# A change to a kernel

A Trainium2 kernel in raw Bass. Each change is traced through the code before it is run; then its result is given, and at the end why.

## The inputs

From the reference program:

~~~python
D_MODEL = 1024
BATCH = 1
SEQ = 256
DEPTH = 2
DEC_BATCH = 8
DEC_SEQ = 4
PAST_LEN = 2048
PAGE_SIZE = 128
D_MIX = D_MODEL
D_A = D_MIX // 4
D_B = D_MIX // 4
D_C = D_MIX // 4
D_D = D_MIX - D_A - D_B - D_C
CONV_A_W = 31
CONV_C_W = 3
CHUNK = 128
N_HEADS_B = 4
HD_B = D_B // N_HEADS_B
POOL_WINDOWS = (2, 4, 8, 16)
N_POOL_GROUPS = 4
POOL_GC = D_D // N_POOL_GROUPS
POOL_PAST = 15
D_IN = 2 * D_A + 2 * D_B + 3 * D_C + D_D
SPLIT_POINTS = (D_A, 2 * D_A, 2 * D_A + D_B, 2 * D_A + 2 * D_B, 2 * D_A + 2 * D_B + D_C,
                2 * D_A + 2 * D_B + 2 * D_C, 2 * D_A + 2 * D_B + 3 * D_C)
D_FF = (7 * D_MODEL) // 2
N_EXPERTS = 8
TOP_K = 2
MOE_BLOCK = 128
N_DENSE = (DEPTH + 1) // 2
N_MOE = DEPTH // 2
ALPHA = (2.0 * DEPTH) ** 0.25
BETA = (8.0 * DEPTH) ** -0.25
LN_EPS = 1e-5
kernel_name = "hymba_conv_gmlp_pool_deepnorm_decode"
~~~

The reference program's inputs, by name, type and shape:

~~~text
x_prompt: float32 [1, 256, 1024]
x_sample: float32 [8, 4, 1024]
state_conv_a: float32 [2, 8, 30, 256]
state_conv_c: float32 [2, 8, 2, 256]
state_pool_d: float32 [2, 8, 15, 256]
ln_in_g: float32 [1024]
ln_in_b: float32 [1024]
w_in: float32 [2, 1024, 2048]
conv_a_w: float32 [2, 31, 256]
conv_a_b: float32 [2, 256]
ln_a_g: float32 [2, 256]
ln_a_b: float32 [2, 256]
ln_v_g: float32 [2, 256]
ln_v_b: float32 [2, 256]
w_s: float32 [2, 4, 128, 128]
b_s: float32 [2, 4, 128]
conv_c_w: float32 [2, 3, 256]
w_pool: float32 [2, 4, 64, 64]
pool_scale: float32 [2, 256]
w_out: float32 [2, 1024, 1024]
ln_mix_g: float32 [2, 1024]
ln_mix_b: float32 [2, 1024]
w_ff_gate: float32 [1, 1024, 3584]
w_ff_up: float32 [1, 1024, 3584]
w_ff_down: float32 [1, 3584, 1024]
w_router: float32 [1, 1024, 8]
w_e_gate: float32 [1, 8, 1024, 3584]
w_e_up: float32 [1, 8, 1024, 3584]
w_e_down: float32 [1, 8, 3584, 1024]
ln_ffn_g: float32 [2, 1024]
ln_ffn_b: float32 [2, 1024]
~~~

## The kernel

This version passes the check below. Parts that the changes do not touch are left out, as marked.

~~~python
from contextlib import ExitStack
import numpy as np
import concourse.bass as bass
from concourse import mybir
ALU = mybir.AluOpType
ACT = mybir.ActivationFunctionType
AX_X = mybir.AxisListType.X
F32 = mybir.dt.float32
F32R = mybir.dt.float32r
I32 = mybir.dt.int32
P = 128
DEPTH, D_MODEL, SEQ, DEC_BATCH, DEC_SEQ = 2, 1024, 256, 8, 4
N_SAMPLE = DEC_BATCH * DEC_SEQ
TOKENS = SEQ + N_SAMPLE
KB = D_MODEL // P
MB = 2
TAPS_A, TAPS_C, POOL_PAST = 31, 3, 15
PAST_A, PAST_C = TAPS_A - 1, TAPS_C - 1
HEADS, CHUNK = 4, 128
D_FF, N_EXPERTS = 3584, 8
# ... lines 21 to 23 left out
TT = 3
TC = TOKENS + 2
XW = 304
TILE_ROWS = [P, P, TOKENS - 2 * P]
SLOTS = 6
SPLIT = 3
FPC = 2
CH = KB * FPC * P
# ... lines 32 to 37 left out
W = 128
# ... lines 39 to 44 left out
LEN_C = PAST_C + SEQ + DEC_BATCH * (PAST_C + DEC_SEQ)
# ... lines 46 to 50 left out
VEC_ALL = 2 * KB + DEPTH * VEC_LAYER
# ... lines 52 to 54 left out
Z_BLOCKS = [2, 3, 0, 1, 6, 7, 4, 5, 14, 15, 12, 13, 8, 9, 10, 11]
# ... lines 56 to 58 left out
LNS = ["in", "v0", "a0", "mix0", "ffn0", "v1", "a1", "mix1", "ffn1"]
# ... lines 60 to 63 left out
def vec_at(name, layer=None):
    if layer is None:
        return {"ln_in_g": 0, "ln_in_b": KB}[name]
    at = 2 * KB + layer * VEC_LAYER
    for n, size in VEC:
        if n == name:
            return at
        at += size
    raise KeyError(name)
def cst_at(name):
    at = 0
# ... lines 75 to 79 left out
def build(nc, t_in, t_out):
    ctx = ExitStack()
    with ctx:
        def sb(name, shape, dt=F32):
            return ctx.enter_context(nc.sbuf_tensor(name, shape, dt))
        def sem(name):
            return ctx.enter_context(nc.semaphore(name))
        ring = [sb(f"ring{i}", [P, CH]) for i in range(SLOTS)]
        w_hi = [sb(f"w_hi{i}", [P, CH], F32R) for i in range(SPLIT)]
        w_lo = [sb(f"w_lo{i}", [P, CH], F32R) for i in range(SPLIT)]
        x_hi = sb("x_hi", [P, KB, XW], F32R)
        x_lo = sb("x_lo", [P, KB, XW], F32R)
# ... lines 92 to 106 left out
        vec = sb("vec", [P, VEC_ALL])
        cst = sb("cst", [P, CST_ALL])
        ones = sb("ones", [P, P])
# ... lines 110 to 113 left out
        bs = sb("bs", [P, DEPTH, MB, TOKENS])
# ... lines 115 to 117 left out
        w_router = sb("w_router", [P, KB, N_EXPERTS])
# ... lines 119 to 123 left out
        rstd_tok = sb("rstd_tok", [P, TT])
        minus_half = sb("minus_half", [P, TT])
        table = sb("table", [1, 1 + MAX_EXTRA], I32)
        bank = [ctx.enter_context(nc.psum_tensor(f"bank{i}", [P, 512], F32)) for i in range(8)]
        def part(buf, at, *dims):
            n = int(np.prod(dims))
            v = buf[:, at:at + n]
            if len(dims) == 2:
                v = v.rearrange("p (a b) -> p a b", a=dims[0])
            if len(dims) == 3:
                v = v.rearrange("p (a b c) -> p a b c", a=dims[0], b=dims[1])
            return v, at + n
        at = 0
        acc_a_w, at = part(work, at, MB, TC)
        sig_w, at = part(work, at, MB, TC)
        gv_w, at = part(work, at, MB, TC)
        gu_w, at = part(work, at, MB, TC)
        cc_w, at = part(work, at, MB, TC)
        acc_a, sig, gv, gu, cc = (v[:, :, 0:TOKENS] for v in (acc_a_w, sig_w, gv_w, gu_w, cc_w))
        vn, at = part(work, at, MB, TOKENS)
        sq_s, at = part(work, at, MB, TOKENS)
        acc_c, at = part(work, at, MB, LEN_C)
        sum_a, at = part(work, at, MB, LEN_D)
        sum_b, at = part(work, at, MB, LEN_D)
        v_tok, at = part(work, at, TT, MB * P)
# ... lines 149 to 155 left out
        sq_l = y
        diag_l, _ = part(ybuf, 0, TT, P)
# ... lines 158 to 164 left out
        r_sum_ffn, _ = part(ybuf, sum_at, TOKENS)
# ... lines 166 to 168 left out
        at = 0
        gate_e, at = part(work, at, 2, GC)
        sel_w, _ = part(bs[:, :, :, :].rearrange("p l b t -> p (l b t)"), 0, TT, W)
# ... lines 172 to 177 left out
        h_tok_hi = over_work("h_tok_hi", [P, TT, D_MODEL])
        h_tok_lo = over_work("h_tok_lo", [P, TT, D_MODEL])
        sel = over_work("sel", [P, TT, 2 * W])
        at = 0
# ... lines 182 to 186 left out
        y_lo = [nc.alloc_sbuf_tensor_at(f"y_lo{e}", [P, KB, W], F32R, offset=o + 4 * KB * W)
                for e, o in enumerate((ext_at, h_at))]
        scat = [scat, nc.alloc_sbuf_tensor_at("scat1", [P, TOKENS], F32R, offset=-(-pool_at // 128) * 128)]
        odd_hi = nc.alloc_sbuf_tensor_at("odd_hi", [P, GB * W], F32R, offset=odd_at)
# ... lines 191 to 196 stand in the diff
        logit, at = part(ybuf, at, TT, N_EXPERTS)
        logit_t, at = part(ybuf, at, TOKENS)
        key, at = part(ybuf, at, TT, N_EXPERTS)
        hot1, at = part(ybuf, at, TT, N_EXPERTS)
        hot2, at = part(ybuf, at, TT, N_EXPERTS)
        chosen, at = part(ybuf, at, TT, N_EXPERTS)
        cand_pos, at = part(ybuf, at, TT, CAND)
        cand_gate, at = part(ybuf, at, TT, CAND)
        col, at = part(ybuf, at, 8, TT)
        counts, at = part(ybuf, at, N_EXPERTS)
        is_extra, at = part(ybuf, at, CAND)
        extra_rank, at = part(ybuf, at, CAND)
        picked, at = part(ybuf, at, MAX_EXTRA, CAND)
        tmp, at = part(ybuf, at, max(MAX_EXTRA, CAND) * CAND)
        tab_f, at = part(ybuf, at, 1 + MAX_EXTRA)
# ... lines 212 to 216 left out
        ident = const("ident")
        before = const("before")
        ring_in = [sem(f"ring_in{i}") for i in range(SLOTS)]
        x_in = [sem("x_in0"), sem("x_in1")]
        vec_in, cst_in, par_in = sem("vec_in"), sem("cst_in"), sem("par_in")
        w_pool_in = sem("w_pool_in")
        past_a, past_c, past_d = sem("past_a"), sem("past_c"), sem("past_d")
        ones_ready, setup = sem("ones_ready"), sem("setup")
        pool_set = sem("pool_set")
# ... lines 226 to 231 stand in the diff
        bias_hi, bias_lo, gate_scaled, up_scaled = sem("bias_hi"), sem("bias_lo"), sem("gate_scaled"), sem("up_scaled")
        conv_a, conv_c = sem("conv_a"), sem("conv_c")
        v_turned, v_tok_act = sem("v_turned"), sem("v_tok_act")
        mixed_b, b_sum, y_b = sem("mixed_b"), sem("b_sum"), sem("y_b")
        pool_sum, pooled, mapped_d, y_d = sem("pool_sum"), sem("pooled"), sem("mapped_d"), sem("y_d")
        w_out_done, ramp_done, wide_done = sem("w_out_done"), sem("ramp_done"), sem("wide_done")
        proj_ready, r_ready, r_summed = sem("proj_ready"), sem("r_ready"), sem("r_summed")
        gate_ready, up_ready, silu_done, act_done = (sem("gate_ready"), sem("up_ready"),
# ... lines 240 to 245 stand in the diff
        route, exp_done, chosen_ready, pos_ready = (sem("route"), sem("exp_done"),
                                                    sem("chosen_ready"), sem("pos_ready"))
        table_ready, chosen_top = sem("table_ready"), sem("chosen_top")
        chunk_done = sem("chunk_done")
        act_hi_done, act_lo_done = sem("act_hi_done"), sem("act_lo_done")
        in_hi_done, in_lo_done = sem("in_hi_done"), sem("in_lo_done")
        prods, summed_s = sem("prods"), sem("summed_s")
        hi_done, lo_done = sem("hi_done"), sem("lo_done")
# ... lines 254 to 270 left out
        for layer in range(DEPTH):
# ... lines 272 to 291 left out
        def cut_no(c):
            return c - sum(w < c for w in whole)
# ... lines 294 to 313 left out
        def in_cuts(stage):
            return KB * ["in", "mix0", "ffn0"].index(stage)
        D_ORDER = [0, 6, 7, 4, 5, 2, 3, 1]
        DEFERRED_BIAS = [vec_at("ln_in_b"), vec_at("ln_mix_b", 0), vec_at("ln_ffn_b", 0)]
        MEAN_BANK = {n: 0 if n == "ffn1" else 7 if n[0] == "a" else 6 for n in LNS}
        TURNS = [(0, 0), (1, 0), (0, 1), (1, 1), (2, 0), (2, 1)]
        block = ctx.enter_context(nc.Block())
        @block.sync
        def _(sp):
# ... lines 323 to 337 left out
            def load_item(i, expert):
                for p, (kind, g, half) in enumerate(item_chunks):
# ... lines 340 to 342 left out
                    sp.wait_ge(lo_done, i * CPI + CUT0 + p - SLOTS + 1)
# ... lines 344 to 359 left out
            for q in range(4):
                sp.wait_ge(ln_out, OUT_AT["ffn1"] + 2 * (q + 1))
                sp.dma_start(y_out[:, 2 * q:2 * q + 2, :], h[:, 2 * q:2 * q + 2, :]).then_inc(st_y, 16)
            sp.wait_ge(st_y, 64)
# ... lines 364 to 383 stand in the diff
                    pe.wait_ge(sq_summed, (KB - 2) * (DEFERRED.index(name) + 1))
                for b in (0, KB - 1) if name in DEFERRED else range(nb):
                    pe.wait_ge(ln_sq, LN_AT[name] + b + 1)
# ... lines 387 to 392 stand in the diff
                for t in range(TT):
                    rows = TILE_ROWS[t]
                    last = mm(bank[7][:, t * P:t * P + rows], rstd_tok[0:rows, t:t + 1].broadcast_to([rows, P]),
                              ident[0:rows, 0:rows], start=True, stop=True)
                last.then_inc(ln_spread, 1)
                yield
            def w_parts(out, c, at, hi, lo, first, last):
                slot = cut_no(c) % SPLIT
                w1, w2 = w_hi[slot][:, at:at + P], w_lo[slot][:, at:at + P]
# ... lines 402 to 432 stand in the diff
                pe.wait_ge(bias_lo, DEFERRED.index("ffn0") + 1)
                for k in range(KB):
                    if k == 6:
                        next(norm)
                    pe.wait_ge(in_lo_done, in_cuts("ffn0") + k + 1)
                    for n in range(n_first):
                        last = w_parts(bank[n][:, 0:TC], c0 + n // FPC, k * FPC * P + Z_BLOCKS[n] % FPC * P,
                                       x_hi[:, k, 0:TC], x_lo[:, k, 0:TC], k == 0, k == KB - 1)
                        if k == KB - 1:
# ... lines 442 to 447 stand in the diff
                    pe.wait_ge(z_scaled, 16 * layer + n - 6 + 1)
                at = Z_BLOCKS[n] % FPC * P
                for k in range(KB):
                    last = w_parts(bank[n % 6][:, 0:TC], c0 + n // FPC, k * FPC * P + at, x_hi[:, k, 0:TC],
                                   x_lo[:, k, 0:TC], k == 0, k == KB - 1)
                last.then_inc(z_ready, 1)
            def mixer(layer, c0, norm):
# ... lines 455 to 493 left out
                for b in range(MB):
                    for half in range(2):
                        head, lo = 2 * b + half, 64 * half
# ... lines 497 to 503 left out
                def project(d, j):
                    c = c1 + j
                    for kk in range(FPC):
                        k = Y_ORDER[j * FPC + kk]
                        at = kk * D_MODEL + d * P
                        last = mm(bank[(6 + d) % 8][:, 0:TOKENS], ring[c % SLOTS][:, at:at + P], y[:, k, :],
                                  start=(j == 0 and kk == 0), stop=(j == KB // FPC - 1 and kk == FPC - 1),
                                  skip_group_check=True)
# ... lines 512 to 541 left out
                norm = ln_sums(f"mix{layer}", r, sq_l, lambda b: pe.wait_ge(r_ready, 2 * KB * layer + KB))
                next(norm)
                return c1 + KB // FPC, norm
            def dense(c0, norm):
                first = [(which, f) for which in range(2) for f in range(FPC)]
# ... lines 547 to 575 left out
                for f in range(FB - FPC):
                    if f % FPC == 0:
                        pe.wait_ge(lo_done, cut_no(c0 + f // FPC) + 1)
# ... lines 579 to 584 left out
                pe.wait_ge(lo_done, cut_no(c0 + GROUPS - 1) + 1)
                pe.wait_ge(act_lo_done, FB)
                for d in range(KB):
                    for f in range(FB - FPC, FB):
                        last = down(f, d)
# ... lines 590 to 595 stand in the diff
            c = dense(c, norm)
# ... lines 597 to 614 stand in the diff
                        last.then_inc(h_turned, 1)
            for half in range(2):
# ... lines 617 to 641 stand in the diff
                last.then_inc(gathered, 1)
            def gather_one(n, half):
                pe.wait_ge(sel_ready, PAIRS + n - N_EXPERTS + 1)
# ... lines 645 to 651 left out
            def parts(out, hi, lo, w_at, columns, first, last):
                slot = (CUT0 + w_at) % SPLIT
                for n, (x, w) in enumerate(((hi, w_hi), (hi, w_lo), (lo, w_hi))):
                    ins = mm(out, x, w[slot][:, columns], start=(first and n == 0), stop=(last and n == 2),
# ... lines 656 to 666 stand in the diff
            def item(i, e, x_from, n_scat, after, x_next=None):
                def hidden(kind, g):
                    out = bank[2 * (g % 2) + (kind == "up")][:, 0:GC]
                    for half in range(2):
# ... lines 671 to 673 left out
                        pe.wait_ge(lo_done, i * CPI + CUT0 + p + 1)
# ... lines 675 to 679 left out
                def turn(g):
# ... lines 681 to 685 left out
                def down(g, half):
                    p = item_place["down", g, half]
                    pe.wait_ge(a_lo_done, i * E_GROUPS + g + 1)
                    pe.wait_ge(lo_done, i * CPI + CUT0 + p + 1)
# ... lines 690 to 700 left out
                for t in range(TT):
                    rows = TILE_ROWS[t]
# ... lines 703 to 761 left out
        def _(act):
            A = nc.scalar.activation
# ... lines 764 to 766 left out
            def ln_squares(name, x, sq):
                for b in range(LN_BLOCKS[name]):
                    act.wait_ge(ln_xc, LN_AT[name] + b + 1)
                    A(sq[:, b, :], x[:, b, :], ACT.Square).then_inc(ln_sq, 1)
            def ln_gain(name, x, out, g, bias, func=ACT.Identity):
                for b in range(LN_BLOCKS[name]):
                    act.wait_ge(ln_xn, OUT_AT[name] + b + 1)
                    A(out[:, b, :], x[:, b, :], func, scale=vec[:, g + b:g + b + 1],
                      bias=vec[:, bias + b:bias + b + 1]).then_inc(ln_out, 1)
            def z_out(layer, n, func, *outs):
                act.wait_ge(z_scaled, 16 * layer + n + 1)
                z, bias = z_to[n][:, 0:TOKENS], z_to[n][:, TOKENS:TOKENS + 1]
# ... lines 779 to 784 left out
            def cut(c):
                if c >= START:
                    item_arrived(act, 0, c - START)
                else:
                    arrived(act, c)
                n = cut_no(c)
                if n >= SPLIT:
                    before_it = split[n - SPLIT]
                    act.wait_ge(stream[before_it][1], stream[before_it][2])
# ... lines 794 to 801 stand in the diff
                for b in range(KB):
                    act.wait_ge(h_scaled, KB * DEFERRED.index(name) + b + 1)
                    A(h[:, b, :], h[:, b, :], ACT.Identity, scale=vec[:, g + b:g + b + 1],
                      bias=vec[:, bias + b:bias + b + 1]).then_inc(h_done, 1)
            def mixer(layer, c0):
# ... lines 807 to 827 left out
                for b in range(MB):
                    act.wait_ge(mapped_d, 2 * layer + b + 1)
                    A(y[:, 6 + b, :], bank[4 + b][:, 0:TOKENS], ACT.Copy,
                      scale=v_at("pool_scale", layer, b)).then_inc(y_d, 1)
                act.wait_ge(v_turned, 2 * layer + 1)
                A(v_tok[:, 0:2, :], bank[6][:, :].rearrange("p (t n) -> p t n", t=2), ACT.Copy).then_inc(v_tok_act, 1)
                act.wait_ge(v_turned, 2 * layer + 2)
                A(v_tok[0:N_SAMPLE, 2, :], bank[7][0:N_SAMPLE, 0:MB * P], ACT.Copy).then_inc(v_tok_act, 1)
                c1 = c0 + len(Z_CHUNKS) + len(OUT_CHUNKS)
                if layer == 0:
                    act.wait_ge(z_ready, 16)
# ... lines 839 to 842 left out
                ln_gain(f"a{layer}", acc_a, y, vec_at("ln_a_g", layer), vec_at("ln_a_b", layer), ACT.Silu)
                if layer:
                    finish("ffn0", vec_at("ln_ffn_g", 0), vec_at("ln_ffn_b", 0))
# ... lines 846 to 863 stand in the diff
                nc.scalar.dma_start(ws_s[:, layer, :, :], t_in["ws_s"][layer].rearrange("h j i -> j h i")).then_inc(par_in, 16)
                nc.scalar.dma_start(bs[:, layer, :, :], t_in["bs_t"][layer].rearrange("(k p) t -> p k t", p=P)).then_inc(par_in, 16)
            nc.scalar.dma_start(w_router[:, :, :], t_in["w_router"][0].rearrange("(k p) e -> p k e", p=P)).then_inc(par_in, 16)
            def hidden_hi(f):
# ... lines 868 to 870 left out
                A(ad_hi[:, f % 2 * TOKENS:(f % 2 + 1) * TOKENS], act_d[:, f, :], ACT.Copy).then_inc(act_hi_done, 1)
# ... lines 872 to 874 left out
            for g in range(GROUPS):
                for f in range(FPC * g, FPC * (g + 1)):
                    act.wait_ge(gate_scaled, f + 1)
                    A(gate_d[:, f % 2, :], gate_d[:, f % 2, :], ACT.Silu,
                      bias=gate_w[:, f % 2, TOKENS:TOKENS + 1]).then_inc(silu_done, 1)
# ... lines 880 to 886 left out
            for g in range(GROUPS):
# ... lines 888 to 893 left out
                if g:
                    cut(DOWN_AT + g + 2)
            scaled_hi("ffn0", r, vec_at("ln_ffn_g", 0))
# ... lines 897 to 903 stand in the diff
                if n == 4:
                    act.wait_ge(pad_ready, 3)
                act.wait_ge(h_turned, n + 1)
                A(h_tok_hi[0:rows, t, half * 512:(half + 1) * 512], bank[2 + 2 * t + half][0:rows, :],
                  ACT.Copy).then_inc(h_tok_hi_done, 1)
            act.wait_ge(route, 5)
            A(col[:, 2, :], col[:, 2, :], ACT.Exp).then_inc(exp_done, 1)
# ... lines 911 to 922 left out
            def item(i, e, after, x_next=None, n_items=None):
                for p in range(CPI + 1):
                    for kind, g in before_split(p):
                        if kind == "silu":
                            act.wait_ge(chunk_done, i * CPI + SPLIT + item_place["gate", g, 1] + 1)
# ... lines 928 to 943 left out
                def cut_next():
                    for p in range(CUT_AHEAD):
                        item_arrived(act, i + 1, p)
                        act.wait_ge(chunk_done, i * CPI + CPI + p + 1)
                        A(w_hi[(CUT0 + p) % SPLIT][:, :], ring[(START + p) % SLOTS][:, :], ACT.Copy).then_inc(hi_done, 1)
# ... lines 949 to 953 left out
                act.wait_ge(chunk_done, i * CPI + SPLIT + CPI)
# ... lines 955 to 957 left out
                for half in range(2):
                    A(y_hi[e][:, 4 * half:4 * half + 4, :], bank[4 + half][:, :].rearrange("p (k n) -> p k n", k=4),
                      ACT.Copy, scale=slot_gate[:, e:e + 1]).then_inc(y_hi_done, 1)
# ... lines 961 to 968 left out
            item(N_EXPERTS - 2, 0, "alone")
            act.wait_ge(table_ready, 1)
# ... lines 971 to 977 stand in the diff
            def v_at(name, layer, b):
                a = vec_at(name, layer) + b
                return vec[:, a:a + 1]
            def centre_block(name, x, b):
                n = D_MODEL if LN_BLOCKS[name] == KB else MB * P
                V.scalar_tensor_tensor(out=x[:, b, :], in0=bank[MEAN_BANK[name]][:, 0:TOKENS], scalar=-1.0 / n,
                                       in1=x[:, b, :], op0=ALU.mult, op1=ALU.add).then_inc(ln_xc, 1)
            def ln_centre(name, x):
                dve.wait_ge(ln_mean, LNS.index(name) + 1)
                for b in range(LN_BLOCKS[name]):
                    centre_block(name, x, b)
            def cut(c):
                n = cut_no(c)
                dve.wait_ge(hi_done, n + 1)
                V.tensor_tensor(w_lo[n % SPLIT][:, :], ring[c % SLOTS][:, :], w_hi[n % SPLIT][:, :].bitcast(F32),
                                ALU.subtract).then_inc(lo_done, 1)
            def bias_parts(bias):
                n = DEFERRED_BIAS.index(bias)
                dve.wait_ge(bias_hi, n + 1)
                V.tensor_tensor(x_lo[:, :, TOKENS:TOKENS + 1], vec[:, bias:bias + KB].unsqueeze(2),
                                x_hi[:, :, TOKENS:TOKENS + 1].bitcast(F32), ALU.subtract).then_inc(bias_lo, 1)
            def scaled_lo(name, x, g, b):
                dve.wait_ge(in_hi_done, in_cuts(name) + b + 1)
                V.scalar_tensor_tensor(out=x_lo[:, b, 0:TOKENS], in0=x[:, b, :], scalar=vec[:, g + b:g + b + 1],
                                       in1=x_hi[:, b, 0:TOKENS].bitcast(F32), op0=ALU.mult,
                                       op1=ALU.subtract).then_inc(in_lo_done, 1)
# ... lines 1004 to 1027 left out
            def ln_variance(name):
# ... lines 1029 to 1031 left out
                for t in range(TT):
                    rows = TILE_ROWS[t]
# ... lines 1034 to 1037 left out
            def ln_scale(name, x):
                dve.wait_ge(ln_spread, LNS.index(name) + 1)
                for b in range(LN_BLOCKS[name]):
                    V.tensor_tensor(x[:, b, :], x[:, b, :], bank[7][:, 0:TOKENS], ALU.mult).then_inc(ln_xn, 1)
# ... lines 1042 to 1055 left out
            def mixer(layer, c0):
# ... lines 1057 to 1060 left out
                for b in range(MB):
                    n = 2 + b
                    z, bias = z_to[n][:, 0:TOKENS], z_to[n][:, TOKENS:TOKENS + 1]
# ... lines 1064 to 1152 left out
                def gate_c():
                    for b in range(MB):
                        n = 14 + b
                        z, bias = z_to[n][:, 0:TOKENS], z_to[n][:, TOKENS:TOKENS + 1]
# ... lines 1157 to 1161 left out
                        rows = acc_c[:, b, SEQ + PAST_C:LEN_C].rearrange("p (s l) -> p s l", s=DEC_BATCH)[:, :, 0:DEC_SEQ]
# ... lines 1163 to 1232 left out
            V.memset(ones[:, :], 1.0).then_inc(ones_ready, 1)
            V.memset(rstd_bc[:, TOKENS:TC], 1.0)
            for v in (x_hi, x_lo):
                V.memset(v[:, :, TOKENS + 1:TC].bitcast(F32), 0.0)
            V.memset(ext_a[:, :, 0:PAST_A], 0.0)
# ... lines 1238 to 1243 stand in the diff
            cut(0)
            for b in range(KB):
                scaled_lo("in", h, vec_at("ln_in_g"), b)
# ... lines 1247 to 1250 left out
            dve.wait_ge(ln_rs, 1)
# ... lines 1252 to 1255 left out
            centre_and_lo("mix0", r, vec_at("ln_mix_g", 0))
            sum_squares("mix0")
            ln_variance("mix0")
# ... lines 1259 to 1264 stand in the diff
                at = f % 2 * TOKENS
                V.tensor_tensor(ad_lo[:, at:at + TOKENS], act_d[:, f, :], ad_hi[:, at:at + TOKENS].bitcast(F32),
                                ALU.subtract).then_inc(act_lo_done, 1)
            for g in range(GROUPS):
# ... lines 1269 to 1279 left out
                for f in range(FPC * g, FPC * (g + 1)):
# ... lines 1281 to 1285 left out
                    V.scalar_tensor_tensor(out=act_d[:, f, :], in0=up_w[:, f % 2, 0:TOKENS],
                                           scalar=up_w[:, f % 2, TOKENS:TOKENS + 1], in1=gate_d[:, f % 2, :],
                                           op0=ALU.add, op1=ALU.mult).then_inc(act_done, 1)
# ... lines 1289 to 1301 left out
            dve.wait_ge(ln_rs, LNS.index("ffn0") + 1)
            cut(DOWN_AT + GROUPS + 2)
            keep_rstd("ffn0")
# ... lines 1305 to 1312 stand in the diff
                ins.then_inc(route, 1)
                dve.wait_ge(route, steps[0])
            def over_experts(v):
                return v.unsqueeze(2).broadcast_to([P, TT, N_EXPERTS])
            rank8 = const("rank8").unsqueeze(1).broadcast_to([P, TT, N_EXPERTS])
# ... lines 1318 to 1327 stand in the diff
                tops[0] += 1
                dve.wait_ge(chosen_top, tops[0])
                for ins in (
# ... lines 1331 to 1334 left out
                ):
                    ins().then_inc(chosen_top, 1)
# ... lines 1337 to 1340 left out
            step(V.scalar_tensor_tensor(out=logit[:, :, :], in0=hot1[:, :, :], scalar=-3.0e38, in1=logit[:, :, :],
                                        op0=ALU.mult, op1=ALU.add))
            top(logit[:, :, :], hot2[:, :, :], col[:, 1, :])
# ... lines 1344 to 1356 stand in the diff
            step(V.scalar_tensor_tensor(out=item_p, in0=bank[1][:, 0:24].rearrange("p (t e) -> p t e", t=TT),
                                        scalar=1.0, in1=chosen[:, :, :], op0=ALU.add, op1=ALU.mult))
            step(V.tensor_scalar(item_p, item_p, -1.0, None, ALU.add))
            def select(*columns):
                for e, column in enumerate(columns):
                    for t in range(TT):
                        rows = TILE_ROWS[t]
                        last = V.tensor_scalar(sel[0:rows, t, e * W:(e + 1) * W], const("slot")[0:rows, :],
# ... lines 1365 to 1370 stand in the diff
            step(V.tensor_tensor(col[:, 5, :], col[:, 4, :], col[:, 2, :], ALU.mult))
            item_g = item_gate[:, :, 0:N_EXPERTS]
# ... lines 1373 to 1379 stand in the diff
                    yield
                for m in range(LEVELS):
# ... lines 1382 to 1387 left out
                step(V.tensor_tensor(square, const("earlier", CAND),
                                     is_extra[:, :].unsqueeze(1).broadcast_to([P, CAND, CAND]), ALU.mult))
# ... lines 1390 to 1431 left out
            def item(i, e, n_scat, after, x_next=None, n_items=None, beside=iter(())):
                for t in range(TT):
                    rows = TILE_ROWS[t]
                    last = V.tensor_scalar(sel_w[0:rows, t, :], const("slot")[0:rows, :],
                                           item_pos[0:rows, t, bass.ds(i, 1)], item_gate[0:rows, t, bass.ds(i, 1)],
                                           ALU.is_equal, ALU.mult)
# ... lines 1438 to 1586 left out
PARAMS = 3 * DEPTH + 1
# ... lines 1588 to 1604 left out
    c["slot"] = np.tile(np.arange(W), (P, 1))
# ... lines 1606 to 1609 left out
    c["earlier"] = np.tile(np.tril(np.ones((CAND, CAND)), -1).reshape(-1), (P, 1))
# ... lines 1611 to 1617 left out
    rows = np.concatenate([x["x_prompt"].reshape(SEQ, D_MODEL), x["x_sample"].reshape(N_SAMPLE, D_MODEL)])
    arrays["x_t"] = rows.T
    vecs = [x["ln_in_g"].reshape(-1, P), x["ln_in_b"].reshape(-1, P)]
    for layer in range(DEPTH):
# ... lines 1622 to 1627 left out
    bias = np.concatenate([x["b_s"], x["b_s"], np.tile(x["b_s"][:, :, :DEC_SEQ], (1, 1, DEC_BATCH))], axis=2)
# ... lines 1629 to 1654 left out
~~~

## The check

Each version is built for the chip and then run in the instruction-level simulator with its race detector on. The run must end, and the outputs must be finite and agree with the reference within bounds. A version can fail by a data race, a semaphore race, a deadlock, NaN or inf, wrong values, a read of memory that it has not written, or a refusal by the build. The simulator fills memory that was never written with NaN and refuses most reads of bytes that still belong to an earlier tile. The race detector takes semaphore waits and drains, with what follows from them, as order. Queue order serves between TensorE's matmuls and transposes, except in the row-tile case below; on another engine it does not order a compute instruction's write after an earlier compute instruction's read, whatever the distance. It also counts as data races, when nothing orders them, two engines on one PSUM bank and 32-partition quadrant, reads included; two matmuls from different row tiles of one tiling mode into one bank and quadrant; and two Pool instructions in which different Q7 cores both read or both write the same 16 partitions, the cores being counted from each operand's start partition. A wait on an engine's compute instruction covers its earlier compute instructions. Most reads of SBUF or PSUM bytes last written under another tensor's name are refused, padding included.

## Change 1, to the kernel above

~~~diff
--- before.py
+++ after.py
@@ -191,6 +191,10 @@
         odd_lo = nc.alloc_sbuf_tensor_at("odd_lo", [P, GB * W], F32R, offset=odd_at + 4 * GB * W)
         a_hi = [v[:, 0:GB * W].rearrange("p (f n) -> p f n", f=GB) for v in (ad_hi, odd_hi)]
         a_lo = [v[:, 0:GB * W].rearrange("p (f n) -> p f n", f=GB) for v in (ad_lo, odd_lo)]
+        bs_first = bs[:, 0, :, :].rearrange("p b t -> p (b t)")
+        router_g, router_at = part(bs_first, 0, KB, N_EXPERTS)
+        router_b, router_at = part(bs_first, router_at, KB, N_EXPERTS)
+        router_bias, _ = part(bs_first, router_at, N_EXPERTS)
         slot_gate, at = part(ybuf, at, 2)
         item_pos, at = part(ybuf, at, TT, N_ITEMS)
         item_gate, at = part(ybuf, at, TT, N_ITEMS)
@@ -226,6 +230,7 @@
         ln_mean, ln_xc, ln_sq, ln_var = sem("ln_mean"), sem("ln_xc"), sem("ln_sq"), sem("ln_var")
         ln_ve, ln_rs, ln_xn, ln_out = sem("ln_ve"), sem("ln_rs"), sem("ln_xn"), sem("ln_out")
         h_scaled, h_done, sq_summed = sem("h_scaled"), sem("h_done"), sem("sq_summed")
+        x_summed = sem("x_summed")
         ln_spread = sem("ln_spread")
         z_ready, z_act, z_dve = sem("z_ready"), sem("z_act"), sem("z_dve")
         z_scaled, rstd_ready = sem("z_scaled"), sem("rstd_ready")
@@ -240,6 +245,7 @@
                                                      sem("silu_done"), sem("act_done"))
         down_chunk = sem("down_chunk")
         st_a, st_c, st_d, st_v, st_y = sem("st_a"), sem("st_c"), sem("st_d"), sem("st_v"), sem("st_y")
+        router_set, bias_logits, counts_ready = sem("router_set"), sem("bias_logits"), sem("counts_ready")
         logits_ready, logits_out, logits_turned = sem("logits_ready"), sem("logits_out"), sem("logits_turned")
         h_turned, h_tok_hi_done, h_tok_lo_done = sem("h_turned"), sem("h_tok_hi_done"), sem("h_tok_lo_done")
         pad_ready, r_start = sem("pad_ready"), sem("r_start")
@@ -364,20 +370,34 @@
         @block.tensor
         def _(pe):
             mm = nc.tensor.matmul
+            def keep_warm(b, n):
+                for _ in range(n):
+                    mm(bank[b][:, 384:512], ones[:, :], ones[:, :], start=True, stop=True)
             def ln_sums(name, x, sq, ready):
                 n, nb = LNS.index(name), LN_BLOCKS[name]
                 summed = name in SUMMED
                 if summed:
                     use = SUMMED.index(name)
+                    if name == "ffn0":
+                        pe.wait_ge(r_ready, KB + 1)
+                        keep_warm(6, 6)
                     pe.wait_ge(r_summed, (KB - 1) * (use + 1))
                     mm(bank[MEAN_BANK[name]][:, 0:TOKENS], ones[:, :], r_sums[use], start=True, stop=False)
                 left = D_ORDER[7] if name[:3] == "mix" else KB - 1
-                for b in [left] if summed else range(nb):
+                for b in [left] if summed else range(KB // 2) if name == "in" else range(nb):
                     ready(b)
                     last = mm(bank[MEAN_BANK[name]][:, 0:TOKENS], ones[:, :], x[:, b, :],
                               start=(b == 0 and not summed), stop=(b == nb - 1 or summed))
+                if name == "in":
+                    keep_warm(7, 8)
+                    pe.wait_ge(x_summed, KB // 2 - 1)
+                    last = mm(bank[MEAN_BANK[name]][:, 0:TOKENS], ones[:, :], sq[:, 0, :], start=False, stop=True)
                 last.then_inc(ln_mean, 1)
+                if name in ("in", "mix0", "ffn0"):
+                    keep_warm(4, 8)
                 yield
+                if name == "ffn1":
+                    keep_warm(1, 4)
                 if MEAN_BANK[name] == 7:
                     pe.wait_ge(ln_xc, LN_AT[name] + nb)
                 if name in DEFERRED:
@@ -387,6 +407,8 @@
                     last = mm(bank[7][:, 0:TOKENS], ones[:, :], sq[:, b, :], start=(b == 0), stop=(b == nb - 1))
                 last.then_inc(ln_var, 1)
                 yield
+                if name == "ffn1":
+                    keep_warm(1, 7)
                 pe.wait_ge(ln_rs, n + 1)
                 if name == "in":
                     pe.wait_ge(cst_in, 16)
@@ -402,31 +424,37 @@
                 for n, (w, x) in enumerate(((w1, hi), (w1, lo), (w2, hi))):
                     ins = mm(out, w, x, start=(first and n == 0), stop=(last and n == 2), skip_group_check=True)
                 return ins
+            def z_first_chunk(c0, i, norm=None):
+                c = c0 + i
+                slot = cut_no(c) % SPLIT
+                w_slots = {"hi": w_hi[slot], "lo": w_lo[slot]}
+                x_parts = {"hi": x_hi, "lo": x_lo}
+                order = (("hi", "hi"), ("lo", "hi"), ("hi", "lo")) if i == 0 else (("hi", "hi"), ("hi", "lo"), ("lo", "hi"))
+                for turn, (w, x) in enumerate(order):
+                    if w == "lo":
+                        if norm is not None:
+                            next(norm)
+                        pe.wait_ge(lo_done, cut_no(c) + 1)
+                    elif turn == 0:
+                        pe.wait_ge(hi_done, cut_no(c) + 1)
+                    for k in range(KB):
+                        if i == 0 and turn == 0:
+                            pe.wait_ge(in_hi_done, in_cuts("in") + k + 1)
+                        if i == 0 and x == "lo":
+                            pe.wait_ge(in_lo_done, in_cuts("in") + k + 1)
+                        for n in range(FPC * i, FPC * (i + 1)):
+                            at = k * FPC * P + Z_BLOCKS[n] % FPC * P
+                            last = mm(bank[n][:, 0:TC], w_slots[w][:, at:at + P], x_parts[x][:, k, 0:TC],
+                                      start=(turn == 0 and k == 0), stop=(turn == 2 and k == KB - 1),
+                                      skip_group_check=True)
+                            if turn == 2 and k == KB - 1:
+                                last.then_inc(z_ready, 1)
             def z_first(layer, c0, norm):
                 if layer == 0:
-                    slot = cut_no(c0) % SPLIT
                     pe.wait_ge(bias_lo, 1)
-                    for turn, (w, x) in enumerate(((w_hi, x_hi), (w_lo, x_hi), (w_hi, x_lo))):
-                        if turn == 0:
-                            pe.wait_ge(hi_done, cut_no(c0) + 1)
-                        if turn == 1:
-                            pe.wait_ge(lo_done, cut_no(c0) + 1)
-                        for k in range(KB):
-                            if turn == 0:
-                                pe.wait_ge(in_hi_done, in_cuts("in") + k + 1)
-                            if turn == 2:
-                                pe.wait_ge(in_lo_done, in_cuts("in") + k + 1)
-                            for n in range(FPC):
-                                at = k * FPC * P + Z_BLOCKS[n] % FPC * P
-                                last = mm(bank[n][:, 0:TC], w[slot][:, at:at + P], x[:, k, 0:TC],
-                                          start=(turn == 0 and k == 0), stop=(turn == 2 and k == KB - 1),
-                                          skip_group_check=True)
-                                if turn == 2 and k == KB - 1:
-                                    last.then_inc(z_ready, 1)
+                    z_first_chunk(c0, 0)
+                    z_first_chunk(c0, 1, norm)
                     next(norm)
-                    z_block(layer, 2, c0)
-                    next(norm)
-                    z_block(layer, 3, c0)
                     return
                 n_first = 4
                 pe.wait_ge(lo_done, cut_no(c0) + n_first // FPC)
@@ -442,6 +470,16 @@
                             last.then_inc(z_ready, 1)
                 next(norm)
             def z_block(layer, n, c0):
+                if layer == 0 and n == 4:
+                    c = c0 + n // FPC
+                    slot, at = cut_no(c) % SPLIT, Z_BLOCKS[n] % FPC * P
+                    for turn, (w, x) in enumerate(((w_hi, x_hi), (w_hi, x_lo), (w_lo, x_hi))):
+                        pe.wait_ge(lo_done if turn == 2 else hi_done, cut_no(c) + 1)
+                        for k in range(KB):
+                            last = mm(bank[n][:, 0:TC], w[slot][:, k * FPC * P + at:k * FPC * P + at + P], x[:, k, 0:TC],
+                                      start=(turn == 0 and k == 0), stop=(turn == 2 and k == KB - 1), skip_group_check=True)
+                    last.then_inc(z_ready, 1)
+                    return
                 if n % FPC == 0:
                     pe.wait_ge(lo_done, cut_no(c0 + n // FPC) + 1)
                 if n >= 6:
@@ -590,6 +628,7 @@
                     last.then_inc(proj_ready, 1)
                 return c0 + GROUPS
             pe.wait_ge(ones_ready, 1)
+            keep_warm(7, 8)
             norm = ln_sums("in", h, sq_l, lambda b: pe.wait_ge(x_in[b // 4], 16))
             next(norm)
             c, norm = mixer(0, 0, norm)
@@ -597,18 +636,30 @@
             norm = ln_sums("ffn0", r, sq_l, lambda b: pe.wait_ge(r_ready, KB + b + 1))
             next(norm)
             c, norm = mixer(1, c, norm)
-            for _ in norm:
-                pass
+            def raw_logits(first, last):
+                for k in range(first, last):
+                    ins = mm(bank[0][0:N_EXPERTS, 0:TOKENS], router_g[:, k, :], r[:, k, :], start=(k == 0),
+                             stop=(k == KB - 1))
+                return ins
+            pe.wait_ge(router_set, 4)
+            mm(bank[1][:, 96:96 + N_EXPERTS], ones[:, :], router_bias[:, :], start=True, stop=True).then_inc(bias_logits, 1)
+            next(norm)
+            raw_logits(0, 4)
+            next(norm)
+            raw_logits(4, KB).then_inc(logits_ready, 1)
             def turn_tokens(t, k):
                 rows = TILE_ROWS[t]
                 return nc.tensor.transpose(bank[2 + 2 * t + k // 4][0:rows, k % 4 * P:(k % 4 + 1) * P],
                                            h[:, k, t * P:t * P + rows], ident)
             for k in range(KB):
                 pe.wait_ge(ln_out, OUT_AT["mix1"] + k + 1)
-                last = mm(bank[0][0:N_EXPERTS, 0:TOKENS], w_router[:, k, :], h[:, k, :], start=(k == 0),
-                          stop=(k == KB - 1))
-                if k == KB - 1:
-                    last.then_inc(logits_ready, 1)
+                if k == 4:
+                    pe.wait_ge(logits_out, 1)
+                    for t in range(TT):
+                        rows = TILE_ROWS[t]
+                        last = nc.tensor.transpose(bank[1][0:rows, 64 + t * 8:64 + t * 8 + 8],
+                                                   logit_t[0:8, t * P:t * P + rows], ident[0:8, 0:8])
+                    last.then_inc(logits_turned, 1)
                 for t in range(2):
                     last = turn_tokens(t, k)
                     if k % 4 == 3:
@@ -617,25 +668,23 @@
                 for k in range(4 * half, 4 * half + 4):
                     last = turn_tokens(2, k)
                 last.then_inc(h_turned, 1)
-            pe.wait_ge(logits_out, 1)
-            for t in range(TT):
-                rows = TILE_ROWS[t]
-                last = nc.tensor.transpose(bank[1][0:rows, 64 + t * 8:64 + t * 8 + 8], logit_t[0:8, t * P:t * P + rows],
-                                           ident[0:8, 0:8])
-            last.then_inc(logits_turned, 1)
+            keep_warm(0, 12)
             pe.wait_ge(chosen_ready, 1)
-            for t in range(TT):
-                for s in range(t + 1):
-                    mm(bank[1][:, t * 8:t * 8 + 8], (before if s == t else ones)[:, :], chosen[:, s, :],
-                       start=(s == 0), stop=(s == t))
+            all_chosen = chosen.rearrange("p t e -> p (t e)")
+            mm(bank[1][:, 0:24], before[:, :], all_chosen[:, 0:24], start=True, stop=False, skip_group_check=True)
+            mm(bank[1][:, 8:24], ones[:, :], all_chosen[:, 0:16], start=False, stop=False, skip_group_check=True)
+            mm(bank[1][:, 16:24], ones[:, :], all_chosen[:, 0:8], start=False, stop=True,
+               skip_group_check=True).then_inc(pos_ready, 1)
             for s in range(TT):
-                last = mm(bank[1][:, 24:32], ones[:, :], chosen[:, s, :], start=(s == 0), stop=(s == TT - 1))
-            last.then_inc(pos_ready, 1)
-            def gather_pair(p, q):
+                last = mm(bank[0][:, 300:308], ones[:, :], chosen[:, s, :], start=(s == 0), stop=(s == TT - 1))
+            last.then_inc(counts_ready, 1)
+            def gather_pair(p, q, first=False):
                 pe.wait_ge(sel_ready, p + 1)
                 for k in range(2 * q, 2 * q + 2):
                     for t in range(TT):
                         for rows in (h_tok_hi, h_tok_lo):
+                            if first and k % 4 == 0 and rows is h_tok_lo:
+                                pe.wait_ge(h_tok_lo_done, 6 if k else t + 2)
                             last = mm(bank[2 + q % 2][:, k % 2 * 2 * W:(k % 2 + 1) * 2 * W],
                                       rows[:, t, k * P:(k + 1) * P], sel[:, t, :],
                                       start=(t == 0 and rows is h_tok_hi), stop=(t == TT - 1 and rows is h_tok_lo))
@@ -656,11 +705,13 @@
                              skip_group_check=True)
                 return ins
             pe.wait_ge(pad_ready, 3)
-            pe.wait_ge(h_tok_lo_done, 6)
+            pe.wait_ge(h_tok_hi_done, 6)
+            pe.wait_ge(h_tok_lo_done, 2)
+            keep_warm(3, 10)
             for q in range(4):
                 if q >= 2:
                     pe.wait_ge(x_lo_done, q - 1)
-                gather_pair(0, q)
+                gather_pair(0, q, True)
             pe.sem_inc(chunk_done, SPLIT)
             pe.sem_inc(added, PAIRS * KB)
             pe.sem_inc(scattered, (PAIRS - 1) * KB)
@@ -794,8 +845,8 @@
                 A(w_hi[n % SPLIT][:, :], ring[c % SLOTS][:, :], ACT.Copy).then_inc(hi_done, 1)
             def bias_parts(bias):
                 A(x_hi[:, :, TOKENS:TOKENS + 1], vec[:, bias:bias + KB].unsqueeze(2), ACT.Copy).then_inc(bias_hi, 1)
-            def scaled_hi(name, x, g):
-                for b in range(KB):
+            def scaled_hi(name, x, g, first=0, last=KB):
+                for b in range(first, last):
                     act.wait_ge(ln_xc, LN_AT[name] + b + 1)
                     A(x_hi[:, b, 0:TOKENS], x[:, b, :], ACT.Copy, scale=vec[:, g + b:g + b + 1]).then_inc(in_hi_done, 1)
             def finish(name, g, bias):
@@ -846,18 +897,19 @@
                 else:
                     finish("in", vec_at("ln_in_g"), vec_at("ln_in_b"))
                     cut(c1 + 2)
-            def large_ln(name, g, bias):
+            def large_ln(name, x, g, bias):
                 ln_squares(name, r, sq_l)
                 for b in range(KB):
                     act.wait_ge(ln_xn, OUT_AT[name] + b + 1)
-                    A(h[:, b, :], r[:, b, :], ACT.Identity, scale=vec[:, g + b:g + b + 1],
+                    A(h[:, b, :], x[:, b, :], ACT.Identity, scale=vec[:, g + b:g + b + 1],
                       bias=vec[:, bias + b:bias + b + 1]).then_inc(ln_out, 1)
             act.wait_ge(vec_in, 16)
             bias_parts(vec_at("ln_in_b"))
+            scaled_hi("in", h, vec_at("ln_in_g"), 0, 2)
             cut(0)
-            scaled_hi("in", h, vec_at("ln_in_g"))
+            scaled_hi("in", h, vec_at("ln_in_g"), 2)
+            cut(1)
             ln_squares("in", h, sq_l)
-            cut(1)
             cut(2)
             for layer in range(DEPTH):
                 nc.scalar.dma_start(ws_t[:, layer, :, :], t_in["ws_t"][layer].rearrange("h j i -> j h i")).then_inc(par_in, 16)
@@ -897,7 +949,7 @@
             ln_squares("ffn0", r, sq_l)
             cut(DOWN_AT + GROUPS + 2)
             mixer(1, DOWN_AT + GROUPS)
-            large_ln("mix1", vec_at("ln_mix_g", 1), vec_at("ln_mix_b", 1))
+            large_ln("mix1", h, vec_at("ln_mix_g", 1), vec_at("ln_mix_b", 1))
             act.wait_ge(st_v, 128)
             for n, (t, half) in enumerate(TURNS):
                 rows = TILE_ROWS[t]
@@ -971,7 +1023,7 @@
             n_items = act.value_load(table[0:1, 0:1], min_val=N_EXPERTS, max_val=N_EXPERTS + MAX_EXTRA)
             with act.Fori(N_EXPERTS - 1, n_items) as i:
                 item(i, 1, "one", None, n_items)
-            large_ln("ffn1", vec_at("ln_ffn_g", 1), vec_at("ln_ffn_b", 1))
+            large_ln("ffn1", r, vec_at("ln_ffn_g", 1), vec_at("ln_ffn_b", 1))
         @block.vector
         def _(dve):
             V = nc.vector
@@ -1238,6 +1290,12 @@
             V.memset(ext_c[:, :, 0:PAST_C], 0.0)
             V.memset(ext_d[:, :, 0:POOL_PAST], 0.0)
             V.memset(sum_a[:, :, 0:1], 0.0).then_inc(ones_ready, 1)
+            dve.wait_ge(x_in[1], 16)
+            for b in range(KB // 2 + 1, KB):
+                if b > KB // 2 + 1:
+                    dve.wait_ge(x_summed, b - KB // 2 - 1)
+                V.tensor_tensor(sq_l[:, 0, :], h[:, KB // 2, :] if b == KB // 2 + 1 else sq_l[:, 0, :], h[:, b, :],
+                                ALU.add).then_inc(x_summed, 1)
             dve.wait_ge(vec_in, 16)
             bias_parts(vec_at("ln_in_b"))
             ln_centre("in", h)
@@ -1259,6 +1317,15 @@
             dve.wait_ge(ln_rs, LNS.index("mix0") + 1)
             cut(DENSE_AT + 2)
             keep_rstd("mix0")
+            dve.wait_ge(par_in, PARAMS * 16)
+            g, b = vec_at("ln_mix_g", 1), vec_at("ln_mix_b", 1)
+            for out, at in ((router_g, g), (router_b, b)):
+                V.tensor_tensor(out[:, :, :], w_router[:, :, :],
+                                vec[:, at:at + KB].unsqueeze(2).broadcast_to([P, KB, N_EXPERTS]),
+                                ALU.mult).then_inc(router_set, 1)
+            dve.wait_ge(router_set, 2)
+            V.tensor_reduce(router_bias[:, :], router_b[:, :, :].rearrange("p k e -> p e k"), AX_X,
+                            ALU.add).then_inc(router_set, 2)
             dve.wait_ge(st_v, 64)
             def hidden_lo(f):
                 dve.wait_ge(act_hi_done, f + 1)
@@ -1305,8 +1372,14 @@
             mixer(1, DOWN_AT + GROUPS)
             residual(2, "ffn0", D_ORDER, 2)
             ln_centre("mix1", r)
+            dve.wait_ge(bias_logits, 1)
+            V.tensor_copy(router_b[:, 0, :], bank[1][:, 96:96 + N_EXPERTS]).then_inc(router_set, 1)
             ln_variance("mix1")
-            ln_scale("mix1", r)
+            def ln_scale_mix1(first, last):
+                for b in range(first, last):
+                    V.tensor_tensor(h[:, b, :], r[:, b, :], bank[7][:, 0:TOKENS], ALU.mult).then_inc(ln_xn, 1)
+            dve.wait_ge(ln_spread, LNS.index("mix1") + 1)
+            ln_scale_mix1(0, 4)
             steps = [0]
             def step(ins):
                 steps[0] += 1
@@ -1318,10 +1391,18 @@
             step(V.memset(logit[:, :, :], 0.0))
             dve.wait_ge(logits_ready, 1)
             V.tensor_copy(logit_t[0:N_EXPERTS, :], bank[0][0:N_EXPERTS, 0:TOKENS]).then_inc(logits_out, 1)
+            ln_scale_mix1(4, 7)
             dve.wait_ge(logits_turned, 1)
-            V.tensor_copy(logit[:, 0:2, :], bank[1][:, 64:80].rearrange("p (t e) -> p t e", t=2))
-            V.tensor_copy(logit[0:N_SAMPLE, 2, :], bank[1][0:N_SAMPLE, 80:88]).then_inc(route, 1)
+            dve.wait_ge(router_set, 5)
+            dve.wait_ge(ln_rs, LNS.index("mix1") + 1)
+            for t in range(TT):
+                rows, at = TILE_ROWS[t], 64 + t * N_EXPERTS
+                last = V.scalar_tensor_tensor(out=logit[0:rows, t, :], in0=bank[1][0:rows, at:at + N_EXPERTS],
+                                              scalar=rstd_tok[0:rows, t:t + 1], in1=router_b[0:rows, 0, :],
+                                              op0=ALU.mult, op1=ALU.add)
+            last.then_inc(route, 1)
             steps[0] += 1
+            ln_scale_mix1(7, KB)
             dve.wait_ge(route, steps[0])
             def top(values, hot, best):
                 V.tensor_reduce(best, values, AX_X, ALU.max).then_inc(chosen_top, 1)
@@ -1344,13 +1425,16 @@
             step(V.tensor_tensor(chosen[:, :, :], hot1[:, :, :], hot2[:, :, :], ALU.add))
             valid = over_experts(const("valid"))
             V.tensor_tensor(chosen[:, :, :], chosen[:, :, :], valid, ALU.mult).then_inc(chosen_ready, 1)
+            step(V.tensor_tensor(col[:, 2, :], col[:, 1, :], col[:, 0, :], ALU.subtract))
             dve.wait_ge(pad_ready, 3)
-            for n, (t, half) in enumerate(TURNS):
-                dve.wait_ge(h_tok_hi_done, n + 1)
-                rows, at = TILE_ROWS[t], slice(half * 512, (half + 1) * 512)
-                V.tensor_tensor(h_tok_lo[0:rows, t, at], bank[2 + 2 * t + half][0:rows, :],
-                                h_tok_hi[0:rows, t, at].bitcast(F32), ALU.subtract).then_inc(h_tok_lo_done, 1)
-            step(V.tensor_tensor(col[:, 2, :], col[:, 1, :], col[:, 0, :], ALU.subtract))
+            def tokens_low(*turns):
+                for n in turns:
+                    t, half = TURNS[n]
+                    dve.wait_ge(h_tok_hi_done, n + 1)
+                    rows, at = TILE_ROWS[t], slice(half * 512, (half + 1) * 512)
+                    V.tensor_tensor(h_tok_lo[0:rows, t, at], bank[2 + 2 * t + half][0:rows, :],
+                                    h_tok_hi[0:rows, t, at].bitcast(F32), ALU.subtract).then_inc(h_tok_lo_done, 1)
+            tokens_low(0, 2)
             dve.wait_ge(pos_ready, 1)
             dve.wait_ge(chosen_ready, 1)
             item_p = item_pos[:, :, 0:N_EXPERTS]
@@ -1365,6 +1449,7 @@
                                                item_pos[0:rows, t, column], None, ALU.is_equal)
                 last.then_inc(sel_ready, 1)
             select(slice(0, 1), slice(1, 2))
+            tokens_low(1, 4, 3, 5)
             dve.wait_ge(exp_done, 1)
             step(V.tensor_scalar(col[:, 3, :], col[:, 2, :], 1.0, None, ALU.add))
             step(V.reciprocal(col[:, 4, :], col[:, 3, :]))
@@ -1373,7 +1458,8 @@
             step(V.tensor_tensor(item_g, hot1[:, :, :], over_experts(col[:, 4, :]), ALU.mult))
             step(V.tensor_tensor(hot2[:, :, :], hot2[:, :, :], over_experts(col[:, 5, :]), ALU.mult))
             step(V.tensor_tensor(item_g, item_g, hot2[:, :, :], ALU.add))
-            step(V.tensor_copy(counts[:, :], bank[1][:, 24:32]))
+            dve.wait_ge(counts_ready, 1)
+            step(V.tensor_copy(counts[:, :], bank[0][:, 300:308]))
             def extra_items():
                 for d in range(KB):
                     V.tensor_scalar(r[:, d, :], h[:, d, :], ALPHA, None, ALU.mult).then_inc(r_start, 1)
~~~

### Trace

1. Hunks in order.
 - Views `router_g`, `router_b`, `router_bias` in `bs[:, 0]`.
 - New semaphores `x_summed`, `router_set`, `bias_logits`, `counts_ready`.
 - PE: `keep_warm` writes `bank[b][:, 384:512]`; the "in" mean takes 4 blocks plus `sq_l[:, 0]`; `z_first_chunk` replaces the layer 0 z code; `z_block` gets a branch for n 4; `raw_logits` reads `r`; logit transposes move to k 4; positions use 3 matmuls in bank 1, counts go to bank 0; `gather_pair` gets inner waits.
 - ACT: `scaled_hi` is split, `cut(1)` precedes the squares, `large_ln` takes `x`.
 - DVE: x sums, router preparation, bias copy, mix1 scale into `h` in pieces, fused logits, `tokens_low` split, counts moved.

2. Router views. `bs[:, 0]` holds 2 * 288 = 576 floats; the views take 64 + 64 + 8 = 136. Layer 1 starts at 576, so mixer 1 is untouched. The DVE waits `par_in` for all 7 DMAs (`PARAMS` = 7), so `bs` and `w_router` have landed. `sel_w` covers floats 0 to 383, but is written in items, after the DVE has passed `logits_ready` and finished with `router_b`. The tensor name stays `bs`.

3. `router_set`. The products add 1 and 1, the DVE waits 2, the reduce adds 2 to reach 4. PE waits 4, writes `bank[1][:, 96:104]` and raises `bias_logits`. The DVE then copies into `router_b[:, 0, :]`, reaching 5. Could that copy race the reduce's read of `router_b`? `bias_logits` follows PE's wait for 4, hence the reduce. The fused logits wait 5.

4. Logit algebra. `router_g` is w * g, `r` is centred, and `ones` sums the bias over partitions. Logit = rstd * raw + bias, which matches the old product of `w_router` with the normalised `h`. `rstd_tok` is guarded by `ln_rs`. The operands are one PSUM input, one SBUF tensor and one SBUF scalar, all from partition 0.

5. Is `r` stable under `raw_logits`? The first `next(norm)` waits `ln_sq` for every block, behind `ln_xc`. The scale now writes `h`, leaving `r` alone. The next write of `r` is in `extra_items`, after `dve.wait_ge(logits_ready, 1)`. Bank 0's group stays open across `next(norm)`, which writes bank 7 only, so its written bits survive.

6. Deadlock around mix1. The DVE scales blocks 0 to 3, waits `logits_ready` (raised before PE's loop), copies, then scales 4 to 6. PE at k 4 needs 5 `ln_out` counts and `logits_out`; both are reachable. The DVE waits `logits_turned`, then scales block 7. PE's k 7 waits for it. The t = 2 transposes into banks 6 and 7 come after 8 `ln_out` counts, so block 7's read of bank 7 is over.

7. "in" mean. The DVE waits `x_in[1]`; b = 5 writes h4 + h5, b = 6 waits 1, b = 7 waits 2, and the count becomes 3. PE waits `KB // 2 - 1` = 3. Blocks 0 to 3 use start at b 0 and never stop; the sum matmul stops. Bank 6 is not disturbed, since the warm matmuls there use bank 7. ACT's square into `sq_l[:, 0]` waits `ln_xc`, which follows `ln_mean` and so PE's read. The DVE's later centring of `h` is ordered by the same chain.

8. `z_first_chunk`. For i 0 the turns are hi/hi, lo/hi, hi/lo, with waits on `hi_done` 1, `lo_done` 1 and `in_lo_done`. For i 1 the third turn calls `next(norm)` (variance), then waits `lo_done` 2; the caller's `next(norm)` spreads. That is two advances, as before. Variance now follows `hi_done` 2; ACT's `cut(1)` is before `ln_squares` and has no slot wait as 1 < SPLIT. Spread needed `lo_done` 2 before the change too, through `z_block(layer, 2, c0)`. `z_ready` reaches 2, then 4, each on a chunk's last read.

9. `z_block` at n 4: slot 2, `hi_done` 3 for two turns, `lo_done` 3 for the third. Block 5 then relies on that `lo_done` wait. `x_lo` was waited for in chunk 0, and `bias_lo` 1 was taken at the top. Bank 4 held only warm matmuls from PE.

10. Warm matmuls against readers. Bank 4 in mix0 and ffn0 follows the mean, behind the last `r_ready`, so no residual read remains. Bank 0 before `chosen_ready` follows `logits_out`. Bank 1 in ffn1 follows its mean over the finished `r`. Bank 3 in `keep_warm(3, 10)` was turn 2; `h_tok_hi_done` 6 covers ACT and `h_tok_lo_done` 2, from `tokens_low(0, 2)`, covers the DVE. Bank 6 in ffn0 waits only `r_ready` KB + 1. Is bank 6 the down output of d 0? The `down` line is left out; `project` uses `(6 + d) % 8`, which puts d 0 there, and the wait fits that map. The printed lines show no conflict.

11. Positions. `before` over columns 0:24 starts; `ones` on tiles 0 and 1 adds into 8:24; `ones` on tile 0 adds into 16:24. Tile 2 gets before(2) + tile 1 + tile 0, and tile 1 gets before(1) + tile 0. The DVE reads bank 1 after `pos_ready` while PE moves to bank 0 for counts, so there is no collision. The counts read waits `counts_ready`; PE's item work in bank 0 is behind gather q 2, which waits `x_lo_done`, a DVE product issued after the counts copy.

12. `gather_pair(0, q, True)`. The lo order is turns 0, 2, 1, 4, 3, 5. For k 0: t 0 waits 2, t 1 waits 3 (turn 1 = (1, 0)), t 2 waits 4 (turn 4 = (2, 0)). k 4 waits 6. Every half is covered. The DVE's later turns need only `h_tok_hi_done` after `pos_ready`, so no cycle forms. Banks 4 to 7, read late, are not written by gathers.

13. `route` 5 for ACT's Exp: memset 1, logits 2, the hot1 step 3, the chosen step 4, the col 2 subtract 5. The subtract has moved earlier but keeps its number.

14. Weighing. No printed line gives a failure. The riskiest new access is `keep_warm(6, 6)` in ffn0, with `pe.wait_ge(r_ready, KB + 1)` as its guard, resting on an unprinted bank map. Among fully printed ones it is the gather's early read of `h_tok_lo`, closed by `6 if k else t + 2`. The forecast is that the version passes.

Verdict before the run: it passes the check (chance of passing: 85 in 100).

### Result

The version passed the check. It also gave the right result on a Trainium2 chip.

## Why change 1 passed

A near version failed with a data race:

~~~text
PsumBankConflict: PSUM bank conflict (core 0): PE WRITE(bank7) and the earlier Activation READ(bank7) both use PSUM bank 7, partitions 0-31, and nothing orders them: the earlier instruction is Activation instruction #268 and engine PE is only synchronized with Activation instructions through #265.
Prior Instruction I-10223 : ACT Activation wait:S[h_turned]>=6 out=[dt.float32r@h_tok_hi_50_set+2560:[[3072, 32], [1, 512]]] in=[dt.float32@bank7_set:[[512, 32], [1, 512]], 0, 1, 0] func=ActivationFunctionType.Copy  update:S[h_tok_hi_done]++1
[cut]
~~~

From that version to this one:

~~~diff
--- before.py
+++ after.py
@@ -706,6 +706,7 @@
                 return ins
             pe.wait_ge(pad_ready, 3)
+            pe.wait_ge(h_tok_hi_done, 6)
             pe.wait_ge(h_tok_lo_done, 2)
-            keep_warm(7, 10)
+            keep_warm(3, 10)
             for q in range(4):
                 if q >= 2:
~~~

The delicate place is the warm-up before the first gathers. ACT reads banks 2 to 7 in the order of `TURNS`. With `pe.wait_ge(h_tok_lo_done, 2)` alone, PE waits for `tokens_low(0, 2)`, whose last wait is `h_tok_hi_done` 3. That covers ACT only through turn 2.

The near version warmed bank 7. ACT's turn 5, `(2, 1)`, reads bank 2 + 4 + 1 = 7. The message shows exactly that: ACT #268, waiting for `h_turned` to reach 6 (`S[h_turned]>=6`), while PE is synchronized through #265, three turns earlier.

This version adds `pe.wait_ge(h_tok_hi_done, 6)`, which orders all six ACT copies. It also warms bank 3, whose readers are turn 2's ACT copy and DVE subtraction, both behind `h_tok_lo_done` 2. The wait alone would not clear bank 7 of the DVE: turn 5's subtraction comes last, at `h_tok_lo_done` 6. The same wait serves the gather's reads of `h_tok_hi` at tile 2, which come when only `h_tok_lo_done` 3 has been waited for.

The rule that two engines on one PSUM bank and quadrant need an order is the message's and the Trainium skill's (PSUM — Partial Sum Buffer); that it holds whatever the columns is the skill's.

The trace in hindsight. The forecast was right. Step 10 decided it: bank 3 was turn 2, `h_tok_hi_done` 6 covers ACT, and `h_tok_lo_done` 2 covers the DVE's `tokens_low(0, 2)`. Step 12's counts recount correctly: 2, 3 and 4 at k 0, then 6 at k 4.



Left-out lines carried part of three steps: the bank that `down` writes (step 10), where `x_lo_done` is raised (step 11) and the run of `route` steps up to 5 (step 13). The pass settles the doubt about `keep_warm(6, 6)` for the checker. The chip run gave right values.

To carry over. When filler matmuls are added to a PSUM bank, or a wait before them is lowered, list every engine's last read of that bank and count which turn each remaining wait reaches, through the waits of the engine it names.
